# A change to a kernel

A Trainium2 kernel in raw Bass. Each change is traced through the code before it is run; then its result is given, and at the end why.

## The inputs

From the reference program:

~~~python
D_MODEL = 1024
BATCH = 1
SEQ = 512
DEPTH = 1
DEC_BATCH = 8
DEC_SEQ = 4
PAST_LEN = 1024
PAGE_SIZE = 128
HEAD_DIM = 64
FOX_HEADS = 8
DSW_HEADS = 8
FOX_W = FOX_HEADS * HEAD_DIM
DSW_W = DSW_HEADS * HEAD_DIM
DSW_WINDOWS = (128, 512, 2048)
DSW_DILATIONS = (1, 4, 16)
DSW_TAPS = DSW_WINDOWS[0] // DSW_DILATIONS[0] + 1
DSW_MAX_WINDOW = max(DSW_WINDOWS)
FFN_HIDDEN = ((8 * D_MODEL + 3 * 256 - 1) // (3 * 256)) * 256
Q_BLOCK = 128
ROPE_THETA = 10000.0
RMS_EPS = 1e-6
SCALE = HEAD_DIM ** -0.5
FORGET_BIAS_BASE = 2.0
IN_SIZES = (FOX_W, FOX_W, FOX_W, FOX_HEADS, DSW_W, DSW_W, DSW_W, D_MODEL, D_MODEL)
IN_COLS = sum(IN_SIZES)
kernel_name = "fox_dilated_window_hybrid_step"
_drawn_inputs = setup_inputs
def setup_inputs(seed: int = 0) -> dict:
    key = jax.random.key(seed)
    ks = iter(jax.random.split(key, 32))
    f32 = jnp.float32
    def nrm(shape, scale=1.0):
        return scale * jax.random.normal(next(ks), shape, f32)
    n_pages = PAST_LEN // PAGE_SIZE
    n_phys = (5 * DEC_BATCH * n_pages + 3) // 4
    win = min(DSW_MAX_WINDOW, PAST_LEN)
    inp = {}
    inp["x_prompt"] = nrm((BATCH, SEQ, D_MODEL))
    inp["x_sample"] = nrm((DEC_BATCH, DEC_SEQ, D_MODEL))
    inp["cache_k_fox"] = nrm((DEPTH, n_phys, PAGE_SIZE, FOX_HEADS, HEAD_DIM))
    inp["cache_v_fox"] = nrm((DEPTH, n_phys, PAGE_SIZE, FOX_HEADS, HEAD_DIM))
    inp["cache_logf_fox"] = jax.nn.log_sigmoid(
        FORGET_BIAS_BASE + 2.0 * jax.random.uniform(next(ks), (DEPTH, n_phys, PAGE_SIZE, FOX_HEADS), f32)
        + nrm((DEPTH, n_phys, PAGE_SIZE, FOX_HEADS), 0.5))
    inp["state_k_dsw"] = nrm((DEPTH, DEC_BATCH, win, DSW_HEADS, HEAD_DIM))
    inp["state_v_dsw"] = nrm((DEPTH, DEC_BATCH, win, DSW_HEADS, HEAD_DIM))
    inp["page_table"] = jax.random.permutation(next(ks), n_phys)[:DEC_BATCH * n_pages].reshape(
        DEC_BATCH, n_pages).astype(jnp.int32)
    inp["norm1_g"] = 1.0 + nrm((DEPTH, D_MODEL), 0.02)
    inp["w_in"] = nrm((DEPTH, D_MODEL, IN_COLS), D_MODEL ** -0.5)
    inp["b_f"] = FORGET_BIAS_BASE + 2.0 * jax.random.uniform(next(ks), (DEPTH, FOX_HEADS), f32)
    inp["q_norm_fox"] = 1.0 + nrm((DEPTH, HEAD_DIM), 0.02)
    inp["k_norm_fox"] = 1.0 + nrm((DEPTH, HEAD_DIM), 0.02)
    inp["q_norm_dsw"] = 1.0 + nrm((DEPTH, HEAD_DIM), 0.02)
    inp["k_norm_dsw"] = 1.0 + nrm((DEPTH, HEAD_DIM), 0.02)
    inp["w_o_fox"] = nrm((DEPTH, FOX_W, D_MODEL), FOX_W ** -0.5)
    inp["w_o_dsw"] = nrm((DEPTH, DSW_W, D_MODEL), DSW_W ** -0.5)
    inp["w_out"] = nrm((DEPTH, D_MODEL, D_MODEL), D_MODEL ** -0.5)
    inp["norm2_g"] = 1.0 + nrm((DEPTH, D_MODEL), 0.02)
    inp["w_gate"] = nrm((DEPTH, D_MODEL, FFN_HIDDEN), D_MODEL ** -0.5)
    inp["w_up"] = nrm((DEPTH, D_MODEL, FFN_HIDDEN), D_MODEL ** -0.5)
    inp["w_down"] = nrm((DEPTH, FFN_HIDDEN, D_MODEL), FFN_HIDDEN ** -0.5)
    return inp
def setup_inputs(seed=0):
    import zlib
    import numpy as np
    out = dict(_drawn_inputs(seed))
    spreads = {}
    factors = {'cache_logf_fox': 3.939,
     'norm1_g': 2.825,
     'q_norm_fox': 8.0,
     'k_norm_fox': 2.821,
     'q_norm_dsw': 8.0,
     'k_norm_dsw': 3.01,
     'norm2_g': 3.91}
    for name, (base, spread) in spreads.items():
        noise = np.random.default_rng([zlib.crc32(name.encode()), seed]).standard_normal(out[name].shape)
        drawn = base * np.exp(spread * noise) if base else spread * noise
        out[name] = __import__('jax').numpy.asarray(drawn.astype(out[name].dtype))
    for name, factor in factors.items():
        out[name] = (out[name] * factor).astype(out[name].dtype)
    return out
~~~

## The kernel

This version passes the check below. Parts that the changes do not touch are left out, as marked.

~~~python
import concourse.bass as bass
from concourse import mybir
from contextlib import ExitStack
D, TP, DB, DS = 1024, 512, 8, 4
TS = DB * DS
T = TP + TS
HALF = T // 2
KT = D // 128
HD, H = 64, 8
W = H * HD
NPAIR = W // 128
FFN, KF = 2816, 22
PAST, PAGE = 1024, 128
NPG = PAST // PAGE
# ... lines 15 to 17 left out
FOX, DSW = 0, 1
NCH = [NPG + 1, 6]
NALL = NCH[0] + NCH[1]
NKF = 3
KD = KF // 2
PASSES = ((0, 0), (0, 1), (1, 0))
COL_F, COL_G = 3 * W, 3 * W + H + 3 * W
BLOCKS = [W, 0, 3 * W + H + W, 3 * W + H, 2 * W, 3 * W + H + 2 * W]
C_ID, C_MEAN, C_ONE, C_TRI, C_NTRI, C_LC, C_COS, C_SIN, C_DM, C_FM = 0, 128, 256, 384, 512, 1408, 1920, 2240, 2560, 2584
C_END = 2588
def program(nc, x_prompt, x_sample, cache_k, cache_v, cache_lf, state_k, state_v, page_table, norm1_g, w_in, b_f,
# ... lines 29 to 32 left out
    ds = bass.ds
    ctx = ExitStack()
    with ctx:
        ctx.enter_context(nc.allow_non_contiguous_dma(reason="small parameter vectors"))
        names = set()
        def sem(name):
            return ctx.enter_context(nc.semaphore(name))
# ... lines 40 to 48 left out
        def put(shape, at=None, part=128):
            n = 1
            for s in shape:
                n *= s
            if at is None:
                at = cur[0]
                cur[0] += n + -n % 8
            assert at + n <= ARENA, (at, n)
            count[0] += 1
            return shaped(nc.alloc_sbuf_tensor_at(f"buffer{count[0]}", [part, n], f32, offset=arena_at + 4 * at)[:, :], shape)
        def put_r(name, shape, at):
            n = 1
            for s in shape:
                n *= s
            assert at + n <= ARENA, (at, n)
            t = nc.alloc_sbuf_tensor_at(name, [128, n], mybir.dt.float32r, offset=arena_at + 4 * at)
            return shaped(t[:, :], shape)
        cp = put([C_END + 4])
        ident = cp[:, C_ID:C_ID + 128]
        mean1 = cp[:, C_MEAN:C_MEAN + 128]
        ones = cp[:, C_ONE:C_ONE + 128]
        tri = cp[:, C_TRI:C_TRI + 128]
# ... lines 71 to 89 left out
        ssum = put([4, 5, H])
        lfx = put([5, H])
        lfe = put([5, H])
        GRat = cur[0]
        lfa = put([5, H])
# ... lines 95 to 101 stand in the diff
        xT = put([KT, T])
        X2at = cur[0]
        put([2 * KT * T + 96])
# ... lines 105 to 151 stand in the diff
        gr = put([2, T], GRat)
        WSD = put_r("wd_split", [2, 2, KD * 128], Z)
        yT = put([2, T], X2at)
        yst = put([2, 5, 128], X2at + 1088)
        bank = [ctx.enter_context(nc.psum_tensor(f"bank{i}", [128, 512], f32)) for i in range(8)]
        def key_slot(ch):
            return ch % NKF if ch < NCH[0] else NKF + ch - NCH[0]
        def key_rows(ch):
# ... lines 160 to 165 stand in the diff
        lay = lambda a: a.rearrange("l b s h d -> (l b) s (h d)")
        kfp_v, vfp_v, kdp_v, vdp_v = [lay(a)[0].rearrange("(t p) n -> p t n", p=128) for a in (kf_p, vf_p, kd_p, vd_p)]
# ... lines 168 to 179 left out
        c_in, p_in, id_in, g_in, f_in = sem("consts_in"), sem("params_in"), sem("ident_in"), sem("norm1_g_in"), sem("wf_in")
# ... lines 181 to 185 left out
        z_init, eps_ok = sem("zeroed"), sem("eps_laid")
        f_ps, lfx_ok, lfe_ok, lf_ok = sem("f_in_psum"), sem("f_biased"), sem("f_act"), sem("logf_ready")
        wq_in = [sem(f"wqkv_in{s}") for s in range(2)]
        wqh_ok, wql_ok = sem("wqkv_hi"), sem("wqkv_lo")
        xh_ok, uh_ok, ah_ok, al_ok = [sem(n) for n in ("xn_hi", "u_hi", "a_hi", "a_lo")]
        z_ps, z_used = sem("z_in_psum"), sem("z_copied")
        zs_ok, zs_sum, zs_std, zs_inv, row_s, row_ok = [sem("row_" + s) for s in ("squared", "summed", "std", "inverse", "step", "done")]
        tr_ps, tr_a, tr_v = sem("qkT_in_psum"), sem("qkT_copied_act"), sem("qkT_copied_dve")
# ... lines 194 to 200 stand in the diff
            "out_rows", "outT_psum", "outT_ready")]
        vf_in, l_in, vd_in = [sem(s) for s in ("vfox_in", "lfox_in", "vdsw_in")]
        k_in = [sem(f"keys_in{s}") for s in range(NKF + NCH[1])]
        w_in_ = [sem(f"w_in{s}") for s in range(4)]
        wh_ok, wl_ok, prod_ps, g_ok = sem("w_hi"), sem("w_lo"), sem("product_halves"), sem("gate_copied")
        cc_ps, cc_ok = sem("sc_in_psum"), sem("sc_ready")
        kt_ps, kt_a, kt_v, ktq = sem("skT_psum"), sem("skT_act"), sem("skT_dve"), sem("skT_used")
        sc_ps, s1_ok, mp_ok, mt_ps, m_col, dg_ok, mb_ps, sub_ok, sp_ok, sum_ok, so_ps, ri_ok, on_ok, ot_ps, sat_ok = [sem("sa_" + n) for n in (
# ... lines 209 to 221 left out
        def _(sp):
# ... lines 223 to 226 left out
            def shift(b):
                sp.dma_start(kds_v[b, 0:PAST - DS], sk_v[b, DS:PAST]).then_inc(cpy, 16)
                sp.dma_start(vds_v[b, 0:PAST - DS], sv_v[b, DS:PAST]).then_inc(cpy, 16)
            for n in range(12):
# ... lines 231 to 233 left out
                sp.dma_start(WQ[:, n % 2], win_v[:, 4 * kh:4 * kh + 4, BLOCKS[blk]:BLOCKS[blk] + W]).then_inc(wq_in[n % 2], 16)
                if n == 1:
                    sp.dma_start(cp[:, C_MEAN:C_END], cpack[:, C_MEAN:C_END]).then_inc(c_in, 16)
# ... lines 237 to 257 stand in the diff
                    if not (first and ch < NKF):
                        sp.wait_ge(kt_ps, b * NALL + (ch - NKF + 1 if ch >= NKF else ch - 8))
                    if ch < NPG:
                        keys(ch, ck_v[ds(page[ch], 1)].rearrange("a g n -> (a g) n"))
                    else:
                        keys(ch, kfs_v[ds(b, 1)].rearrange("a g n -> (a g) n"), DS)
                for n in range(4):
                    if not first:
                        sp.wait_ge(kt_ps, b * NALL - NCH[1] + n + 1)
                    keys(NCH[0] + n, sk_v[ds(b, 1), 512 + 128 * n:640 + 128 * n].rearrange("a g n -> (a g) n"))
                if not first:
                    sp.wait_ge(kt_ps, b * NALL)
# ... lines 270 to 278 stand in the diff
                sp.dma_start(Vf[0:DS, NPG, :], vfs_v[ds(b, 1)].rearrange("a g n -> (a g) n")).then_inc(vf_in, 16)
                if not first:
                    sp.wait_ge(so_ps, 2 * b)
                for n in range(4):
# ... lines 283 to 291 stand in the diff
                elif m < 4:
                    sp.wait_ge(kt_ps, DB * NALL)
                else:
                    sp.wait_ge(wl_ok, 16 + m - 3)
                for k in range(2):
                    sp.dma_start(ring(m % 4)[:, 4 * k:4 * k + 4], wof_v[k][:, :, m * 128:(m + 1) * 128]).then_inc(w_in_[m % 4], 16)
# ... lines 298 to 306 left out
            with sp.Fori(0, KF // 2) as i:
                for s in range(4):
                    sp.wait_ge(wl_ok, 32 + 4 * i + s - 3)
                    sp.dma_start(ring(s), wg_v[s % 2][:, :, ds((2 * i + s // 2) * 128, 128)]).then_inc(w_in_[s], 32)
            for n in range(2, 16):
                m, kh = n // 2, n % 2
                sp.wait_ge(dl_ok, n - 1)
# ... lines 314 to 321 stand in the diff
            nc.gpsimd.memset(Qs, 0.0).then_inc(z_init, 1)
            nc.gpsimd.memset(lfx, 0.0).then_inc(z_init, 1)
            nc.gpsimd.memset(ssum, 1.0).then_inc(z_init, 1)
            nc.gpsimd.memset(ssq, 1.0).then_inc(pad_ok, 1)
            nc.gpsimd.memset(X2f[:, 2 * KT * T:].bitcast(f32), 0.0).then_inc(pad_ok, 1)
            nc.gpsimd.memset(fT[0:8], 0.0).then_inc(pad_ok, 1)
# ... lines 328 to 330 left out
            pool.dma_start(bf, b_f[0:1, :].to_broadcast([128, H])).then_inc(p_in, 16)
# ... lines 332 to 335 left out
            pool.dma_start(lfs_v.rearrange("b s h -> (b s) h"), lfx[0:TS, 4, :]).then_inc(sts, 16)
            for blk, out_p, out_s in ((0, kfp_v, kfs_v), (2, kdp_v, kds_v)):
# ... lines 338 to 349 stand in the diff
                    pool.dma_start(out_s[:, PAST - DS:PAST, :], vrows[0:TS, 4, k * W:(k + 1) * W]).then_inc(sts, 16)
            pool.wait_ge(tr_a, 8)
            pool.wait_ge(tr_v, 8)
            pool.wait_ge(z_init, 3)
# ... lines 354 to 366 stand in the diff
                nc.gpsimd.memset(t[:, NPG, :], 0.0).then_inc(z_init, 1)
            nc.gpsimd.memset(Vd[:, 5, :], 0.0).then_inc(z_init, 1)
            nc.gpsimd.memset(key_rows(NALL - 1), 0.0).then_inc(z_init, 1)
            pool.wait_ge(rb_ok, 2)
            for n in range(16):
                pool.wait_ge(g_ok, 2 * n + 2)
                nc.gpsimd.tensor_tensor(zg[:, n, :], zg[:, n, :], rstd, ALU.mult).then_inc(zn_ok, 1)
        @block.scalar
        def _(act):
# ... lines 376 to 444 left out
            for k in range(2):
                if k == 0:
                    wq_hi(10)
                for t in range(5):
                    P = PT_[t]
                    act.wait_ge(z_ps, 10 * (4 + k) + 5 + t + 1)
                    nc.scalar.activation(vrows[0:P, t, k * W:(k + 1) * W], bank[t][0:P, :], ACT.Copy, scale=rst[0:P, t:t + 1]).then_inc(z_used, 1)
                if k == 0:
                    wq_hi(11)
            act.wait_ge(cT_ps, 1)
# ... lines 455 to 478 stand in the diff
                    nc.scalar.activation(PP[:, u % 2, 0:N], PP[:, u % 2, 0:N], ACT.Exp, bias=negm[:, u % 4],
                                         accum_out=rs[:, u % 4]).then_inc(p_ok, 1)
                if (u - 1) % 2 == 0 and not (first and u < 1):
                    N = 128 * ((u - 1) // 2 + 1)
                    act.wait_ge(pt_ps, 8 * p + u)
                    nc.scalar.copy(PTs[:, 0, 0:N], bank[2][:, 0:N]).then_inc(pt_a, 1)
# ... lines 485 to 537 stand in the diff
            for m in range(8):
                act.wait_ge(zn_ok, m + 9)
                nc.scalar.activation(zg[:, m:m + 9:8, :], zg[:, m:m + 9:8, :], ACT.Sigmoid).then_inc(sg_ok, 1)
            for m in range(8):
                w_hi(18 + m, (18 + m) % 4)
# ... lines 543 to 599 left out
        def _(dve):
# ... lines 601 to 680 left out
            wq_lo(10)
# ... lines 682 to 725 stand in the diff
                    dve.wait_ge(pt_ps, 8 * p + u)
                    V.tensor_copy(PTs[:, 1, 0:N], bank[3][:, 0:N]).then_inc(pt_v, 1)
                if not (first and u < 2):
# ... lines 729 to 732 left out
                    dve.wait_ge(o_ps, n + 1)
# ... lines 734 to 739 stand in the diff
            for u in range(2):
                step(8, u, DSW, last=True)
            hq = lambda a: a.rearrange("p c (h q) -> p c h q", q=DS)
# ... lines 743 to 760 stand in the diff
                            keysT(b + 1, ch)
                dve.wait_ge(cc_ok, b + 1)
                dve.wait_ge(sc_ps, b + 1)
                sc = hq(bank[2][:, 0:NALL * 32].rearrange("p (c n) -> p c n", n=32))
                V.tensor_tensor(hq(S1)[:, part[0]], sc[:, part[0]], cneg.rearrange("p c (h e) -> p c h e", e=1).to_broadcast([128, NCH[0], H, DS]), ALU.add).then_inc(s1_ok, 1)
                V.tensor_tensor(hq(S1)[:, part[1]], sc[:, part[1]], dmask.rearrange("p c (e q) -> p c e q", e=1).to_broadcast([128, NCH[1], H, DS]), ALU.add).then_inc(s1_ok, 1)
                dve.wait_ge(s1_ok, 3 * b + 1)
                V.tensor_tensor(hq(S1)[:, NPG], hq(S1)[:, NPG], fmask.rearrange("p (a q) -> p a q", a=1).to_broadcast([128, H, DS]), ALU.add).then_inc(s1_ok, 1)
                dve.wait_ge(s1_ok, 3 * b + 3)
                for k in range(2):
                    V.reduce_max(mp[:, 32 * k:32 * k + 32], S1[:, part[k]].rearrange("p c n -> p n c"), AX.X).then_inc(mp_ok, 1)
                keys_next(1)
                dve.wait_ge(mt_ps, b + 1)
                if not last:
                    sums_of_logf(b + 1)
                V.reduce_max(mcol[0:64], bank[5][0:64, 0:128], AX.X).then_inc(m_col, 1)
                dve.wait_ge(m_col, b + 1)
                V.tensor_scalar(dg[0:64], ident[0:64, 0:64], mcol[0:64], None, ALU.mult).then_inc(dg_ok, 1)
                dve.wait_ge(mb_ps, b + 1)
                for k in range(2):
                    V.tensor_tensor(S1[:, part[k]], S1[:, part[k]], bank[5][:, 32 * k:32 * k + 32].rearrange("p (a n) -> p a n", a=1).to_broadcast([128, NCH[k], 32]), ALU.subtract).then_inc(sub_ok, 1)
                keys_next(3)
                dve.wait_ge(sp_ok, b + 1)
# ... lines 784 to 790 stand in the diff
                dve.wait_ge(ri_ok, b + 1)
                for k in range(2):
                    i = V.tensor_scalar(onr[:, k, :], bank[4][:, 128 * k:128 * k + 128], ri[:, k:k + 1], None, ALU.mult)
                i.then_inc(on_ok, 1)
                dve.wait_ge(ot_ps, b + 1)
                for k in range(2):
# ... lines 797 to 811 stand in the diff
            for m in range(8):
                c0, b0 = 16 + m, 4 * (m % 2)
                dve.wait_ge(prod_ps, 2 * c0 + 2)
# ... lines 815 to 887 left out
        def _(pe):
            mm = nc.tensor.matmul
# ... lines 890 to 954 left out
            for u in range(16):
# ... lines 956 to 965 left out
                nc.tensor.transpose(bank[b0 + 1][:, 0:TS], rows[0:TS, blk, 4, c * 128:(c + 1) * 128], ident[0:TS, 0:TS]).then_inc(tr_ps, 1)
            pe.wait_ge(cT_sb, 1)
            for h in range(H):
                if h >= 2:
                    pe.wait_ge(cb_sb, h - 1)
                mm(bank[6 + h % 2][:, :], sel[0:8, h, :], negcT[0:8], start=True, stop=True).then_inc(cb_ps, 1)
# ... lines 972 to 977 stand in the diff
                    N = 128 * (i + 1)
# ... lines 979 to 986 stand in the diff
                    pe.wait_ge(p_ok, n + 1)
# ... lines 988 to 993 left out
                if not (first and u < 2):
# ... lines 995 to 1001 left out
                    for c in range(v // 2 + 1):
                        x = mm(bank[4 + v % 2][:, 0:HD], PTs[:, v % 2, c * 128:(c + 1) * 128], vrows[:, c, hcol:hcol + HD], start=(c == 0), stop=(c == v // 2))
                    x.then_inc(o_ps, 1)
                if (u - 3) % 2 == 1 and not (first and u < 4):
# ... lines 1006 to 1014 stand in the diff
            for u in range(2):
                step(8, u, last=True)
            block_out(7, 3)
            pe.wait_ge(at_ok, 32)
            pe.wait_ge(z_init, 9)
            pe.wait_ge(Qs_ok, 4)
# ... lines 1021 to 1032 left out
            def scores(b, ch):
                pe.wait_ge(kt_v if ch % 2 else kt_a, (7 if ch % 2 else 8) * b + ch // 2 + 1)
                k = 0 if ch < NCH[0] else 1
                for c in range(NPAIR):
# ... lines 1037 to 1058 stand in the diff
                    pe.wait_ge(cc_ok, b)
                mm(bank[5][:, 128:200], ntri[:, 384:512], lfp.rearrange("p c h -> p (c h)"), start=True, stop=False)
                for c in range(NPG):
                    x = mm(bank[5][:, 128 + 8 * (c + 1):200].rearrange("p (c h) -> p c h", h=H), ntri[:, 768:896],
                           lfp[:, c:c + 1, :].to_broadcast([128, NPG - c, H]), start=False, stop=(c == NPG - 1))
                x.then_inc(cc_ps, 1)
            def outputs(b, first):
# ... lines 1066 to 1070 left out
                for k in range(2):
                    pe.wait_ge((vf_in, vd_in)[k], 16 * NCH[k] * (b + 1))
                    for ch in range(NCH[k]):
                        for c in range(NPAIR):
# ... lines 1075 to 1108 stand in the diff
            keys_T(0, 0, True)
            keys_T(0, 1, True)
# ... lines 1111 to 1122 stand in the diff
            def merged(m, s, first):
                pe.wait_ge(wl_ok, 16 + m + 1)
# ... lines 1125 to 1226 left out
    for ch in range(6):
# ... lines 1228 to 1237 left out
def kernel(**inputs):
# ... lines 1239 to 1244 left out
    for name, a in [(n, inputs[n]) for n in _INS] + [("cpack", cpack), ("selin", selin)]:
        a = np.ascontiguousarray(a)
        arrays["in_" + name] = a
        args.append(nc.dram_tensor("in_" + name, a.shape, mybir.dt.from_np(a.dtype), kind="ExternalInput").ap())
# ... lines 1249 to 1251 left out
    for i, shape in enumerate(outs):
        args.append(nc.dram_tensor(f"out_{i}", shape, mybir.dt.float32, kind="ExternalOutput").ap())
# ... lines 1254 to 1256 left out
~~~

## The check

Each version is built for the chip and then run in the instruction-level simulator with its race detector on. The run must end, and the outputs must be finite and agree with the reference within bounds. A version can fail by a data race, a semaphore race, a deadlock, NaN or inf, wrong values, a read of memory that it has not written, or a refusal by the build. The simulator fills memory that was never written with NaN and refuses most reads of bytes that still belong to an earlier tile. The race detector takes semaphore waits and drains, with what follows from them, as order. Queue order serves between TensorE's matmuls and transposes, except in the row-tile case below; on another engine it does not order a compute instruction's write after an earlier compute instruction's read, whatever the distance. It also counts as data races, when nothing orders them, two engines on one PSUM bank and 32-partition quadrant, reads included; two matmuls from different row tiles of one tiling mode into one bank and quadrant; and two Pool instructions in which different Q7 cores both read or both write the same 16 partitions, the cores being counted from each operand's start partition. A wait on an engine's compute instruction covers its earlier compute instructions. Most reads of SBUF or PSUM bytes last written under another tensor's name are refused, padding included.

## Change 1, to the kernel above

~~~diff
--- before.py
+++ after.py
@@ -95,7 +95,6 @@
         negcT = put([TP], part=8)
         Qs = put([2, DB, NPAIR, 2, DS])
         mx = put([4, 1])
-        mx2 = put([4, 1])
         negm = put([4, 1])
         rs = put([4, 1])
         rinv = put([4, 1])
@@ -105,47 +104,47 @@
         X2f = put_r("x_split", [2 * KT * T + 96], X2at)
         X2 = X2f[:, 0:2 * KT * T].rearrange("p (a k n) -> p a k n", a=2, k=KT)
         Z = cur[0]
-        WQ = put([2, 4, W], Z)
-        WQs = put_r("wqkv_split", [2, 2, 4, W], Z + 4096)
-        rows = put([4, 5, W], Z + 12288)
-        xrow = put([5, D], Z + 12288)
-        vrows = put([5, 2 * W], Z + 22528)
-        sq = put([2, T], Z + 27648)
-        sqx = put([D], Z + 27648)
-        rt = put([2, W], Z + 28736)
-        wf = put([KT, H], Z + 29760)
-        xgs = put([KT, TS], Z + 29824)
-        dgx = put([5, 128], Z + 30080)
-        fT = put([640], Z + 30720, part=8)
-        qkT = put([16, T], Z)
-        negc = put([H, TP], Z + 12288)
-        ndiag = put([H, 4, 128], Z + 16384)
-        PP = put([2, TP], Z + 20480)
-        PTs = put([2, TP], Z + 21504)
-        Arow = put([2, 128], Z + 32144)
-        AT = put([2, NPAIR, T], Z + 27792)
+        rows = put([4, 5, W], Z)
+        xrow = put([5, D], Z)
+        WQ = put([2, 4, W], Z + 10240)
+        sq = put([2, T], Z + 14336)
+        sqx = put([D], Z + 14336)
+        rt = put([2, W], Z + 15424)
+        WQs = put_r("wqkv_split", [2, 2, 4, W], Z + 16896)
+        vrows = put([5, 2 * W], Z + 25600)
+        wf = put([KT, H], Z + 30720)
+        xgs = put([KT, TS], Z + 30784)
+        dgx = put([5, 128], Z + 31040)
+        fT = put([640], Z + 31680, part=8)
+        qT = put([2 * NPAIR, T], Z + 16896)
+        AT = put([2, NPAIR, T], Z + 16896)
+        kT = put([2 * NPAIR, T], Z + 21248)
+        negc = put([H, TP], Z + 12544)
+        PP = put([2, TP], Z + 2048)
+        PTs = put([2, TP], Z + 3072)
+        Arow = put([2, 128], Z + 30720)
         WR = put([4, 1024], Z)
         WS = put_r("w_split", [2, 2, 1024], Z + 4096)
         zg = put([16, T], Z + 8192)
-        Vf = put([NCH[0], W], Z + 16896)
-        Vd = put([NCH[1], W], Z + 21504)
-        Kr = put([5, W], Z + 24576)
+        Vf = put([NCH[0], W], Z + 21248)
+        Vd = put([NCH[1], W], Z + 25856)
+        Kr = put([5, W], Z + 28928)
         Kx = put([4, W], Z + 2048)
-        lfp = put([NCH[0], H], Z + 27136)
-        cneg = put([NCH[0], H], Z + 27208)
-        mp = put([128], Z + 27280)
-        mcol = put([1], Z + 27408)
-        dg = put([64], Z + 27416)
-        ps_ = put([2, NPAIR, 32], Z + 27480)
-        ri = put([2], Z + 27736)
-        KTs = put([3, W], Z + 32144)
-        S1 = put([NALL, 32], Z + 33680)
-        Ahl = put_r("a_split", [2, 2 * NPAIR, T], Z + 16896)
+        KTs = put([3, W], Z + 31488)
+        S1 = put([NALL, 32], Z + 33024)
+        lfp = put([NCH[0], H], Z + 33504)
+        cneg = put([NCH[0], H], Z + 33576)
+        mp = put([128], Z + 33648)
+        mcol = put([1], Z + 33776)
+        dg = put([64], Z + 33784)
+        ps_ = put([2, NPAIR, 32], Z + 33848)
+        ri = put([2], Z + 34104)
+        Ahl = put_r("a_split", [2, 2 * NPAIR, T], Z + 21248)
         M2 = put_r("m_split", [2, KT, T], Z + 8192)
-        tg = put([2, T], Z + 25600)
-        sq2 = put([2, T], Z + 26688)
+        tg = put([2, T], Z + 29952)
+        sq2 = put([2, T], Z + 31040)
         std2 = rstd
-        tmpM = put([2, T], Z + 32800)
+        tmpM = put([2, T], Z + 32128)
         Hhl = put_r("h_split", [2, KF, T], Z + 8192)
         sg = put([2, T], Z + 32128)
         tmpH = put([T], Z + 33216)
@@ -160,6 +159,16 @@
             n = key_slot(ch)
             return Kr[:, n, :] if n < 5 else Kx[:, n - 5, :]
         TB = (0, 1, 3)
+        GP = 7
+        HALF_STEPS = [0]
+        for e in (4, 5, 4, 5, 4, 5, 4, 5, 4, 5, 4, 5, 5, 5):
+            HALF_STEPS.append(HALF_STEPS[-1] + e)
+        def half_at(t):
+            return max(e for e in range(2 * GP) if HALF_STEPS[e] <= t)
+        def gate_share(t):
+            e = half_at(t)
+            w, o = HALF_STEPS[e + 1] - HALF_STEPS[e], t - HALF_STEPS[e]
+            return e // 2, 24 * (e % 2) + 24 * o // w, 24 * (e % 2) + 24 * (o + 1) // w
         xp_v = x_prompt[0].rearrange("(t p) n -> p t n", p=128)
         xs_v = x_sample.rearrange("b s n -> (b s) n")
         win_v = w_in[0].rearrange("(k p) n -> p k n", p=128)
@@ -194,7 +203,7 @@
         st_k = sem("rows_stored")
         st_lf = sem("logf_stored")
         sts = sem("sample_rows_stored")
-        cT_ps, cT_sb, cb_ps, cb_sb, nd_ok = sem("cT_in_psum"), sem("cT_ready"), sem("c_in_psum"), sem("negc_ready"), sem("ndiag_ready")
+        cT_ps, cT_sb, cb_ps, cb_sb, st_v = sem("cT_in_psum"), sem("cT_ready"), sem("c_in_psum"), sem("negc_ready"), sem("v_rows_stored")
         Qs_ok = sem("Qs_ready")
         s_ps, s_mx, s_nm, p_ok, pt_ps, pt_a, pt_v, o_ps, r_ok, a_ok, at_ps, at_ok = [sem("pa_" + s) for s in (
             "scores", "max_step", "negmax", "probs", "probsT_psum", "probsT_act", "probsT_dve", "out_psum", "recip",
@@ -237,21 +246,27 @@
                     sp.dma_start(wf, win_v[:, :, COL_F:COL_F + H]).then_inc(f_in, 16)
                 if n % 2 and n >= 3:
                     shift(blk - 1)
+            ring = lambda s: WR[:, s].rearrange("p (k n) -> p k n", n=128)
             sp.wait_ge(p_in, 16 * N_PARAM)
-            sp.wait_ge(sts, 16 * 5)
+            sp.wait_ge(tr_ps, 16)
+            sp.wait_ge(st_k, 16 * 4)
+            for n in range(GP + 1):
+                if n >= 2:
+                    sp.wait_ge(wl_ok, n - 1)
+                sp.dma_start(ring(n % 2), win_v[:, :, COL_G + n * 128:COL_G + (n + 1) * 128]).then_inc(w_in_[n % 2], 32)
+            sp.wait_ge(sts, 16 * 3)
+            sp.wait_ge(st_v, 16 * 2)
             sp.wait_ge(at_ok, 32)
             sp.wait_ge(z_init, 9)
-            ring = lambda s: WR[:, s].rearrange("p (k n) -> p k n", n=128)
-            def pages(b, first):
+            def pages(b, s, first):
                 page = [sp.value_load(ptab[0:1, ds(b * NPG + n, 1)], min_val=0, max_val=n_phys - 1) for n in range(NPG)]
                 if not first:
                     sp.wait_ge(cc_ps, b)
                 sp.dma_start(lfp[0:DS, NPG, :], lfs_v[ds(b, 1)].rearrange("a g n -> (a g) n")).then_inc(l_in, 16)
                 for n in range(NPG):
                     sp.dma_start(lfp[:, n, :], cl_v[ds(page[n], 1)].rearrange("a g n -> (a g) n")).then_inc(l_in, 16)
-                if not first:
-                    sp.wait_ge(wl_ok, 2 * b - 1)
-                sp.dma_start(ring(0), win_v[:, :, ds(COL_G + b * 256, 128)]).then_inc(w_in_[0], 32)
+                sp.wait_ge(wl_ok, GP + b)
+                sp.dma_start(ring(s), win_v[:, :, ds(COL_G + (GP + 1) * 128 + b * 128, 128)]).then_inc(w_in_[s], 32)
                 def keys(ch, src, rows=128):
                     sp.dma_start(key_rows(ch)[0:rows], src).then_inc(k_in[key_slot(ch)], 16)
                 for ch in range(NCH[0]):
@@ -270,9 +285,6 @@
                 keys(NALL - 1, kds_v[ds(b, 1), PAST - DS:PAST].rearrange("a g n -> (a g) n"), DS)
                 keys(NALL - 2, sk_v[ds(b, 1), 0:512].rearrange("a (g r) n -> (a g) r n", r=16)[:, 0:4, :])
                 if not first:
-                    sp.wait_ge(wl_ok, 2 * b)
-                sp.dma_start(ring(1), win_v[:, :, ds(COL_G + b * 256 + 128, 128)]).then_inc(w_in_[1], 32)
-                if not first:
                     sp.wait_ge(so_ps, 2 * b - 1)
                 for n in range(NPG):
                     sp.dma_start(Vf[:, n, :], cv_v[ds(page[n], 1)].rearrange("a g n -> (a g) n")).then_inc(vf_in, 16)
@@ -283,9 +295,11 @@
                     sp.dma_start(Vd[:, n, :], sv_v[ds(b, 1), 512 + 128 * n:640 + 128 * n].rearrange("a g n -> (a g) n")).then_inc(vd_in, 16)
                 sp.dma_start(Vd[:, 4, :], sv_v[ds(b, 1), 0:512].rearrange("a (g r) n -> (a g) r n", r=16)[:, 0:4, :]).then_inc(vd_in, 16)
                 sp.dma_start(Vd[0:DS, 5, :], vds_v[ds(b, 1), PAST - DS:PAST].rearrange("a g n -> (a g) n")).then_inc(vd_in, 16)
-            pages(0, True)
-            with sp.Fori(1, DB) as b:
-                pages(b, False)
+            pages(0, 0, True)
+            with sp.Fori(0, (DB - 2) // 2) as i:
+                for s in (1, 0):
+                    pages(2 * i + 2 - s, s, False)
+            pages(DB - 1, 1, False)
             for m in range(8):
                 if m < 2:
                     sp.wait_ge(wl_ok, 16 + m - 1)
@@ -314,8 +328,9 @@
                 sp.dma_start(WDr[:, kh], wd_v[:, KD * kh:KD * kh + KD, m * 128:(m + 1) * 128]).then_inc(wd_in[kh], 16)
             sp.wait_ge(cpy, 16 * 2 * DB)
             sp.wait_ge(st_k, 16 * 4)
+            sp.wait_ge(st_v, 16 * 2)
             sp.wait_ge(st_lf, 16)
-            sp.wait_ge(sts, 16 * 5)
+            sp.wait_ge(sts, 16 * 3)
         @block.gpsimd
         def _(pool):
             nc.gpsimd.memset(epsc, EPS).then_inc(eps_ok, 1)
@@ -338,12 +353,12 @@
                 pool.wait_ge(row_ok, 5 * blk + 5)
                 pool.dma_start(out_p, rows[:, blk, 0:4, :]).then_inc(st_k, 16)
                 if blk == 0:
-                    pool.dma_start(out_s.rearrange("b s n -> (b s) n"), rows[0:TS, blk, 4, :]).then_inc(sts, 16)
+                    pool.dma_start(out_s.rearrange("b s n -> (b s) n"), rows[0:TS, blk, 4, :]).then_inc(st_k, 16)
                 else:
-                    pool.dma_start(out_s[:, PAST - DS:PAST, :], rows[0:TS, blk, 4, :]).then_inc(sts, 16)
+                    pool.dma_start(out_s[:, PAST - DS:PAST, :], rows[0:TS, blk, 4, :]).then_inc(st_k, 16)
             for k, out_p, out_s in ((0, vfp_v, vfs_v), (1, vdp_v, vds_v)):
                 pool.wait_ge(z_used, 5 * (4 + k) + 5)
-                pool.dma_start(out_p, vrows[:, 0:4, k * W:(k + 1) * W]).then_inc(st_k, 16)
+                pool.dma_start(out_p, vrows[:, 0:4, k * W:(k + 1) * W]).then_inc(st_v, 16)
                 if k == 0:
                     pool.dma_start(out_s.rearrange("b s n -> (b s) n"), vrows[0:TS, 4, k * W:(k + 1) * W]).then_inc(sts, 16)
                 else:
@@ -354,13 +369,11 @@
             for k in range(2):
                 for j in range(2):
                     nc.gpsimd.tensor_copy(Qs[64 * j:64 * j + 64, k, :, :, j, :],
-                                          qkT[64 * j:64 * j + 64, 8 + 4 * k:12 + 4 * k, TP:T].rearrange("p c (b q) -> p b c q", q=DS)).then_inc(Qs_ok, 1)
+                                          qT[64 * j:64 * j + 64, 4 * k:4 * k + 4, TP:T].rearrange("p c (b q) -> p b c q", q=DS)).then_inc(Qs_ok, 1)
             pool.wait_ge(Qs_ok, 4)
-            for h in range(H):
-                pool.wait_ge(cb_sb, h + 1)
-                nc.gpsimd.tensor_tensor(ndiag[:, h], negc[:, h].rearrange("p (c n) -> p c n", n=128),
-                                        tri.rearrange("p (a n) -> p a n", a=1).to_broadcast([128, 4, 128]), ALU.add).then_inc(nd_ok, 1)
             pool.wait_ge(at_ok, 32)
+            pool.wait_ge(st_v, 16 * 2)
+            pool.wait_ge(sts, 16 * 3)
             nc.gpsimd.memset(mp, 0.0).then_inc(z_init, 1)
             nc.gpsimd.memset(ps_, 1.0).then_inc(z_init, 1)
             for t in (Vf, lfp):
@@ -455,24 +468,42 @@
             nc.scalar.copy(negcT[0:8], bank[6][0:8, :]).then_inc(cT_sb, 1)
             for u in range(0, 16, 2):
                 blk, c = u // 4, u % 4
-                dst = qkT[:, 8 * (blk % 2) + 4 * (blk // 2) + c]
+                dst = (kT, qT)[blk % 2][:, 4 * (blk // 2) + c]
                 sc = 1.0 if blk % 2 == 0 else HD ** -0.5
                 act.wait_ge(tr_ps, u + 1)
                 b0 = 2 * (u % 3)
                 nc.scalar.activation(dst[:, 0:TP], bank[b0][:, :], ACT.Copy, scale=sc)
                 nc.scalar.activation(dst[:, TP:T], bank[b0 + 1][:, 0:TS], ACT.Copy, scale=sc).then_inc(tr_a, 1)
-            act.wait_ge(st_k, 16 * 4)
-            act.wait_ge(sts, 16 * 5)
             for h in range(H):
                 act.wait_ge(cb_ps, h + 1)
                 nc.scalar.copy(negc[:, h], bank[6 + h % 2][:, :]).then_inc(cb_sb, 1)
+            def w_hi(c, s, first=False, gates=False):
+                if isinstance(c, int) and c < 16 or gates:
+                    act.wait_ge(w_in_[s], 16 * (c - s) + 32)
+                else:
+                    act.wait_ge(w_in_[s], 8 * (c - s) - 128 + (256 if s < 2 else 0) + 32)
+                if not first:
+                    act.wait_ge(prod_ps, 2 * c - 2)
+                nc.scalar.copy(WS[:, s % 2, 0], WR[:, s]).then_inc(wh_ok, 1)
+            def gate(n, hf, e):
+                act.wait_ge(prod_ps, 2 * n + hf + 1)
+                act.wait_ge(c_in, 16)
+                nc.scalar.copy(zg[:, ds(n, 1), hf * HALF:(hf + 1) * HALF].rearrange("p a n -> p (a n)"),
+                               bank[e][:, 0:HALF]).then_inc(g_ok, 1)
             def outT(p, i):
                 n = 4 * p + i
                 act.wait_ge(at_ps, n + 1)
                 nc.scalar.copy(AT[:, p // 4, p % 4, i * 128:(i + 1) * 128],
-                               bank[6 + i % 2][:, 0:128]).then_inc(at_ok, 1)
+                               bank[6][:, 0:128]).then_inc(at_ok, 1)
+            def gate_parts(t):
+                e = half_at(t)
+                if t and half_at(t - 1) != e:
+                    gate((e - 1) // 2, (e - 1) % 2, 7)
+                if e % 2 == 0 and t == HALF_STEPS[e] + 2:
+                    w_hi(e // 2 + 1, (e // 2 + 1) % 2)
             def step(p, u, first=False, last=False):
                 if not last:
+                    gate_parts(8 * p + u)
                     i = u // 2
                     N = 128 * (i + 1)
                     act.wait_ge(s_nm, 8 * p + u + 1)
@@ -485,53 +516,42 @@
                 if (u - 4) % 2 == 1 and not (first and u < 5):
                     v = (u - 4) % 8
                     outT(p if u >= 4 else p - 1, v // 2)
+            act.wait_ge(st_k, 16 * 4)
+            w_hi(0, 0, True)
             for p in range(8):
                 for u in range(8):
                     step(p, u, first=p == 0)
+            gate(GP - 1, 1, 7)
             for u in (1, 3):
                 outT(7, (u + 4) // 2)
-            def w_hi(c, s, first=False, gates=False):
-                if isinstance(c, int) and c < 16 or gates:
-                    act.wait_ge(w_in_[s], 16 * (c - s) + 32)
-                else:
-                    act.wait_ge(w_in_[s], 8 * (c - s) - 128 + (256 if s < 2 else 0) + 32)
-                if not first:
-                    act.wait_ge(prod_ps, 2 * c - 2)
-                nc.scalar.copy(WS[:, s % 2, 0], WR[:, s]).then_inc(wh_ok, 1)
-            def gate(b, s, hf):
-                act.wait_ge(prod_ps, 4 * b + 2 * s + hf + 1)
-                act.wait_ge(c_in, 16)
-                nc.scalar.copy(zg[:, ds(2 * b + s, 1), hf * HALF:(hf + 1) * HALF].rearrange("p a n -> p (a n)"),
-                               bank[6 + hf][:, 0:HALF]).then_inc(g_ok, 1)
             act.wait_ge(z_init, 9)
             def keysT(b, ch):
                 act.wait_ge(kt_ps, b * NALL + ch + 1)
                 nc.scalar.copy(KTs[:, ch % 3], bank[TB[ch % 3]][:, :]).then_inc(kt_a, 1)
-            def batch(b, first=False, last=False):
+            def batch(b, s, last=False):
                 def keys_next(*chs):
                     for ch in chs:
                         if not last:
                             keysT(b + 1, ch)
-                w_hi(2 * b + 1, 1, first, gates=True)
-                keys_next(0)
-                gate(b, 0, 0)
-                keys_next(2)
+                w_hi(GP + 2 + b, 1 - s, gates=True)
+                keys_next(0, 2)
                 act.wait_ge(sub_ok, 2 * b + 2)
                 nc.scalar.activation(S1, S1, ACT.Exp).then_inc(sp_ok, 1)
-                keys_next(4, 6, 8)
-                gate(b, 0, 1)
-                w_hi(2 * b + 2, 0, gates=True)
-                keys_next(10)
-                gate(b, 1, 0)
-                keys_next(12, 14)
-                gate(b, 1, 1)
-            w_hi(0, 0, True)
+                keys_next(4)
+                gate(GP + 1 + b, 0, 6)
+                keys_next(6, 8, 10, 12, 14)
+                gate(GP + 1 + b, 1, 7)
             for ch in range(0, NALL, 2):
                 keysT(0, ch)
-            batch(0, first=True)
-            with act.Fori(1, DB - 1) as b:
-                batch(b)
-            batch(DB - 1, last=True)
+                if ch == 8:
+                    gate(GP, 0, 6)
+                    w_hi(GP + 1, 0)
+            gate(GP, 1, 7)
+            batch(0, 0)
+            with act.Fori(0, (DB - 2) // 2) as i:
+                for s in (1, 0):
+                    batch(2 * i + 2 - s, s)
+            batch(DB - 1, 1, last=True)
             w_hi(17, 1)
             for k in range(2 * NPAIR):
                 hi(Ahl[:, 0, k], AT[:, k // NPAIR, k % NPAIR], sat_ok, 4 * DB, ah_ok)
@@ -682,44 +702,42 @@
             wq_lo(11)
             for u in range(1, 16, 2):
                 blk, c = u // 4, u % 4
-                dst = qkT[:, 8 * (blk % 2) + 4 * (blk // 2) + c]
+                dst = (kT, qT)[blk % 2][:, 4 * (blk // 2) + c]
                 sc = 1.0 if blk % 2 == 0 else HD ** -0.5
                 dve.wait_ge(tr_ps, u + 1)
                 b0 = 2 * (u % 3)
                 V.tensor_scalar(dst[:, 0:TP], bank[b0][:, :], sc, None, ALU.mult)
                 V.tensor_scalar(dst[:, TP:T], bank[b0 + 1][:, 0:TS], sc, None, ALU.mult).then_inc(tr_v, 1)
-            dve.wait_ge(nd_ok, H)
             dve.wait_ge(cb_sb, H)
+            def w_lo(c, s):
+                dve.wait_ge(wh_ok, c + 1)
+                V.tensor_tensor(WS[:, s % 2, 1], WR[:, s], WS[:, s % 2, 0].bitcast(f32), ALU.subtract).then_inc(wl_ok, 1)
             def step(p, u, kind, first=False, last=False):
                 if not last:
+                    g, t = half_at(8 * p + u), 8 * p + u
+                    if g % 2 == 0 and t == HALF_STEPS[g] + 3:
+                        w_lo(g // 2 + 1, (g // 2 + 1) % 2)
                     i, j, e = u // 2, u % 2, u % 4
                     N = 128 * (i + 1)
                     n = 8 * p + u
                     dve.wait_ge(s_ps, n + 1)
                     if not (first and u < 2):
                         dve.wait_ge(pt_ps, n - 1)
-                    mxs = (14 * p + sum(2 if v >= 2 else 1 for v in range(u))) if kind == FOX else (56 + 8 * (p - 4) + u)
+                    mxs = 16 * p + 2 * u if kind == FOX else 64 + 8 * (p - 4) + u
                     if kind == FOX:
                         h = 2 * p + j
-                        V.tensor_tensor_reduce(PP[:, u % 2, i * 128:N], bank[u % 2][:, i * 128:N],
-                                               ndiag[:, h, i, :],
+                        V.tensor_tensor(bank[u % 2][:, i * 128:N], bank[u % 2][:, i * 128:N], tri, ALU.add).then_inc(s_mx, 1)
+                        mxs = mxs + 1
+                        dve.wait_ge(s_mx, mxs)
+                        V.tensor_tensor_reduce(PP[:, u % 2, 0:N], bank[u % 2][:, 0:N], negc[:, h, 0:N],
                                                1.0, NEG, ALU.add, ALU.max, mx[:, e]).then_inc(s_mx, 1)
                         mxs = mxs + 1
-                        last_mx = mx
-                        if i > 0:
-                            dve.wait_ge(s_mx, mxs)
-                            V.tensor_tensor_reduce(PP[:, u % 2, 0:i * 128], bank[u % 2][:, 0:i * 128],
-                                                   negc[:, h, 0:i * 128],
-                                                   1.0, mx[:, e], ALU.add, ALU.max, mx2[:, e]).then_inc(s_mx, 1)
-                            mxs = mxs + 1
-                            last_mx = mx2
                     else:
                         V.tensor_tensor_reduce(PP[:, u % 2, 0:N], bank[u % 2][:, 0:N], logc[:, (3 - i) * 128:512],
                                                1.0, NEG, ALU.add, ALU.max, mx[:, e]).then_inc(s_mx, 1)
                         mxs = mxs + 1
-                        last_mx = mx
                     dve.wait_ge(s_mx, mxs)
-                    V.tensor_scalar(negm[:, e], last_mx[:, e], -1.0, None, ALU.mult).then_inc(s_nm, 1)
+                    V.tensor_scalar(negm[:, e], mx[:, e], -1.0, None, ALU.mult).then_inc(s_nm, 1)
                 if (u - 1) % 2 == 1 and not (first and u < 1):
                     v = (u - 1) % 8
                     N = 128 * (v // 2 + 1)
@@ -734,6 +752,7 @@
                     if not (first and u < 6):
                         dve.wait_ge(at_ps, (8 * p + u - 2 - v % 2) // 2 - 1)
                     V.tensor_scalar(Arow[:, (v // 2) % 2, 64 * (v % 2):64 * (v % 2) + 64], bank[4 + v % 2][:, 0:HD], rinv[:, v % 4], None, ALU.mult).then_inc(a_ok, 1)
+            w_lo(0, 0)
             for p in range(8):
                 for u in range(8):
                     step(p, u, FOX if p < 4 else DSW, first=p == 0)
@@ -743,18 +762,14 @@
             part = [slice(0, NCH[0]), slice(NCH[0], NALL)]
             def own(k, j):
                 return bank[4][64 * j:64 * j + 64, 128 * k:128 * k + 128].rearrange("p (c x) -> p c x", x=32)[:, :, DS * j:DS * j + DS]
-            def w_lo(c, s):
-                dve.wait_ge(wh_ok, c + 1)
-                V.tensor_tensor(WS[:, s % 2, 1], WR[:, s], WS[:, s % 2, 0].bitcast(f32), ALU.subtract).then_inc(wl_ok, 1)
             dve.wait_ge(z_init, 9)
-            w_lo(0, 0)
             def keysT(b, ch):
                 dve.wait_ge(kt_ps, b * NALL + ch + 1)
                 V.tensor_copy(KTs[:, ch % 3], bank[TB[ch % 3]][:, :]).then_inc(kt_v, 1)
             def sums_of_logf(b):
                 dve.wait_ge(cc_ps, b + 1)
                 V.tensor_copy(cneg, bank[5][:, 128:200].rearrange("p (c h) -> p c h", h=H)).then_inc(cc_ok, 1)
-            def batch(b, last=False):
+            def batch(b, s, last=False):
                 def keys_next(*chs):
                     for ch in chs:
                         if not last:
@@ -784,7 +799,7 @@
                 for k in range(2):
                     V.reduce_sum(ps_[:, k, :, 0:8], S1[:, part[k]].rearrange("p c (a n) -> p a n c", n=8), AX.X).then_inc(sum_ok, 1)
                 keys_next(5)
-                w_lo(2 * b + 1, 1)
+                w_lo(GP + 2 + b, 1 - s)
                 keys_next(7)
                 dve.wait_ge(so_ps, 2 * b + 2)
                 V.reciprocal(ri, bank[5][:, 0:2]).then_inc(ri_ok, 1)
@@ -797,15 +812,16 @@
                     for j in range(2):
                         V.tensor_copy(AT[64 * j:64 * j + 64, k, :, ds(TP + b * DS, DS)], own(k, j)).then_inc(sat_ok, 1)
                 keys_next(9)
-                w_lo(2 * b + 2, 0)
                 keys_next(11, 13)
             sums_of_logf(0)
             for ch in range(1, NALL, 2):
                 keysT(0, ch)
-            batch(0)
-            with dve.Fori(1, DB - 1) as b:
-                batch(b)
-            batch(DB - 1, last=True)
+            w_lo(GP + 1, 0)
+            batch(0, 0)
+            with dve.Fori(0, (DB - 2) // 2) as i:
+                for s in (1, 0):
+                    batch(2 * i + 2 - s, s)
+            batch(DB - 1, 1, last=True)
             w_lo(17, 1)
             for k in range(2 * NPAIR):
                 lo(Ahl[:, 1, k], AT[:, k // NPAIR, k % NPAIR], Ahl[:, 0, k], ah_ok, k + 1, al_ok)
@@ -972,6 +988,27 @@
             pe.wait_ge(tr_a, 8)
             pe.wait_ge(tr_v, 8)
             pe.wait_ge(cb_sb, 8)
+            def gate(s, m, e):
+                hf, p, k = m // 24, m // 8 % 3, m % 8
+                a, b = PASSES[p]
+                x = mm(bank[e][:, 0:HALF], WS[:, s, a, k * 128:(k + 1) * 128], X2[:, b, k, hf * HALF:(hf + 1) * HALF], start=(m % 24 == 0), stop=(m % 24 == 23))
+                if m % 24 == 23:
+                    x.then_inc(prod_ps, 1)
+            def gate_step(t):
+                n, m0, m1 = gate_share(t)
+                for m in range(m0, m1):
+                    if m == 0:
+                        pe.wait_ge(wl_ok, n + 1)
+                    if m % 24 == 0 and (n or m):
+                        pe.wait_ge(g_ok, 2 * n + m // 24)
+                    gate(n % 2, m, 7)
+            def gates(n, s, m0, m1):
+                for m in range(m0, m1):
+                    if m == 0:
+                        pe.wait_ge(wl_ok, n + 1)
+                    if m % 24 == 0:
+                        pe.wait_ge(g_ok, 2 * n + m // 24 - 1)
+                    gate(s, m, 6 + m // 24)
             def step(p, u, first=False, last=False):
                 if not last:
                     i, j = u // 2, u % 2
@@ -979,8 +1016,9 @@
                     n = 8 * p + u
                     if not (first and u < 2):
                         pe.wait_ge(s_nm, n - 1)
-                    mm(bank[u % 2][:, 0:N], qkT[64 * j:64 * j + 64, 8 + p, i * 128:(i + 1) * 128], qkT[64 * j:64 * j + 64, p, 0:N],
+                    mm(bank[u % 2][:, 0:N], qT[64 * j:64 * j + 64, p, i * 128:(i + 1) * 128], kT[64 * j:64 * j + 64, p, 0:N],
                        start=True, stop=True).then_inc(s_ps, 1)
+                    gate_step(n)
                 if not (first and u < 1) and not (last and u > 0):
                     v = (u - 1) % 8
                     n = 8 * p + u - 1
@@ -1006,9 +1044,9 @@
                     block_out(p if u >= 4 else p - 1, ((u - 3) % 8) // 2, first)
             def block_out(p, i, first=False):
                 pe.wait_ge(a_ok, 8 * p + 2 * i + 2)
-                if not (first and i < 2):
-                    pe.wait_ge(at_ok, 4 * p + i - 1)
-                nc.tensor.transpose(bank[6 + i % 2][:, 0:128], Arow[:, i % 2, :], ident).then_inc(at_ps, 1)
+                if not (first and i < 1):
+                    pe.wait_ge(at_ok, 4 * p + i)
+                nc.tensor.transpose(bank[6][:, 0:128], Arow[:, i % 2, :], ident).then_inc(at_ps, 1)
             for p in range(8):
                 for u in range(8):
                     step(p, u, first=p == 0)
@@ -1037,22 +1075,6 @@
                     x = mm(bank[2][:, ch * 32 + c * 8:ch * 32 + c * 8 + 8], KTs[:, ch % 3, c * 128:(c + 1) * 128],
                            Qs[:, k, ds(b, 1), c].rearrange("p a j q -> p (a j q)"), start=True, stop=True)
                 return x
-            def gate_wait(b, s, hf, first):
-                if hf == 0:
-                    pe.wait_ge(wl_ok, 2 * b + s + 1)
-                if not (first and s == 0):
-                    pe.wait_ge(g_ok, 4 * b + 2 * s + hf - 1)
-            def gate(s, n):
-                hf, p, k = n // 24, n // 8 % 3, n % 8
-                a, b = PASSES[p]
-                x = mm(bank[6 + hf][:, 0:HALF], WS[:, s, a, k * 128:(k + 1) * 128], X2[:, b, k, hf * HALF:(hf + 1) * HALF], start=(n % 24 == 0), stop=(n % 24 == 23))
-                if n % 24 == 23:
-                    x.then_inc(prod_ps, 1)
-            def gates(b, n0, n1, first):
-                for n in range(n0, n1):
-                    if n % 24 == 0:
-                        gate_wait(b, n // 48, n // 24 % 2, first)
-                    gate(n // 48, n % 48)
             def sums_of_logf(b, first=False):
                 pe.wait_ge(l_in, 16 * 9 * (b + 1))
                 if not first:
@@ -1075,34 +1097,34 @@
                             x = mm(bank[4][32 * c:32 * c + 8, 128 * k:128 * k + 128], S1[:, ch + k * NCH[0], 8 * c:8 * c + 8],
                                    (Vf, Vd)[k][:, ch, 128 * c:128 * c + 128], start=(ch == 0), stop=(ch == NCH[k] - 1))
                     x.then_inc(so_ps, 1)
-            def batch(b, first=False, last=False):
+            def batch(b, s, first=False, last=False):
+                g = GP + 1 + b
                 if not last:
                     sums_of_logf(b + 1)
                     keys_T(b + 1, 0, False)
                     keys_T(b + 1, 1, False)
-                gates(b, 0, 16, first)
+                gates(g, s, 0, 12)
                 pe.wait_ge(mp_ok, 2 * b + 2)
                 nc.tensor.transpose(bank[5][:, 0:128], mp, ident).then_inc(mt_ps, 1)
-                gates(b, 16, 24, first)
+                gates(g, s, 12, 18)
                 pe.wait_ge(dg_ok, b + 1)
                 mm(bank[5][:, 0:64], ones[0:64], dg[0:64], start=True, stop=True).then_inc(mb_ps, 1)
                 for ch in range(NALL):
                     if not last and ch + 2 < NALL:
                         keys_T(b + 1, ch + 2, False)
                     if ch < 7:
-                        gates(b, 24 + 2 * ch, 26 + 2 * ch, first)
+                        gates(g, s, 18 + 2 * ch, 20 + 2 * ch)
                     else:
-                        gates(b, 64 + 4 * (ch - 7), 68 + 4 * (ch - 7), first)
+                        gates(g, s, 40 + ch - 7, 41 + ch - 7)
                     if not last:
                         x = scores(b + 1, ch)
                     if ch == 6:
                         outputs(b, first)
-                        gates(b, 38, 52, first)
+                        gates(g, s, 32, 40)
                         pe.wait_ge(on_ok, b + 1)
                         for k in range(2):
                             x = nc.tensor.transpose(bank[4][:, k * 128:(k + 1) * 128], onr[:, k, :], ident)
                         x.then_inc(ot_ps, 1)
-                        gates(b, 52, 64, first)
                 if not last:
                     x.then_inc(sc_ps, 1)
             sums_of_logf(0, True)
@@ -1111,12 +1133,14 @@
             for ch in range(NALL):
                 if ch + 2 < NALL:
                     keys_T(0, ch + 2, True)
+                gates(GP, GP % 2, 3 * ch, 3 * ch + (3 if ch < NALL - 1 else 6))
                 x = scores(0, ch)
             x.then_inc(sc_ps, 1)
-            batch(0, first=True)
-            with pe.Fori(1, DB - 1) as b:
-                batch(b)
-            batch(DB - 1, last=True)
+            batch(0, 0, first=True)
+            with pe.Fori(0, (DB - 2) // 2) as i:
+                for s in (1, 0):
+                    batch(2 * i + 2 - s, s)
+            batch(DB - 1, 1, last=True)
             pe.wait_ge(sat_ok, 4 * DB)
             pe.wait_ge(g_ok, 4 * DB)
             pe.wait_ge(al_ok, 2 * NPAIR)
~~~

### Trace

1. Hunks in order.
- Buffers: `mx2` goes; the Z arena is re-laid; `qkT` splits into `qT` and `kT`; `ndiag` goes; `AT` takes `qT`'s offset.
- `GP = 7`, `HALF_STEPS`, `half_at`, `gate_share` are added.
- `nd_ok` goes and `st_v` comes.
- SP: eight gate weight loads before attention, then one per batch; batches run as 0, pairs (1,2)…(5,6), 7.
- Pool: sample K stores move to `st_k`, prompt V stores to `st_v`; the `ndiag` adds go; two waits are added.
- ACT: `w_hi` and `gate` run inside attention; `outT` uses bank 6 only.
- DVE: `tri` is added in PSUM, then one reduce; `w_lo` runs inside attention.
- PE: `gate_step` into bank 7, `block_out` into bank 6, `gates` with one chunk per batch.

2. Layout (offsets from Z, in words). Early: rows 0–10240, WQ –14336, sq –15424, rt –16448, WQs 16896–25088, vrows 25600–30720, wf, xgs and dgx to 31680, fT –32320. Only `xrow` and `sqx` share, as intended. Attention: WR slots 0 and 1 0–2048, PP –3072, PTs –4096, WS –8192, zg 8192–16896, negc 12544–16640, qT 16896–21248, kT –25600. Does zg hit negc? zg[8] starts at 8192+8·544 = 12544, so zg[0..7] lie below it; chunks 0–6 are stored in attention and chunk 7 after it. The highest end is ri, 34106, below the old S1 end of 34160, and Z itself falls by 8 words. Space closes.

3. `AT` over `qT`: can an output land on a query still needed? AT[p//4, p%4] is at 544·p, exactly qT[p], and block i covers the same 128 columns. Scores read query block i only at u = 2i and 2i+1. `outT` waits `at_ps`, which follows `a_ok` of 8p+2i+2, thus both heads' scores. Columns TP:T are read by Pool into Qs, and DVE writes them as AT only after `z_init` 9, which follows `pool.wait_ge(Qs_ok, 4)`. Each byte read as qT was last written as qT.

4. Who clears the rows bytes? K stores now give `st_k` 2·2·16 = 64. SP waits `tr_ps` 16 and `st_k` 64 before filling WR. ACT waits `st_k` 64 before `w_hi(0, 0, True)`. DVE does `w_lo(0, 0)` first, which waits `wh_ok` 1, so its PP writes follow the stores as well. PE's transposes precede `cb_ps` 8, which ACT has waited for.

5. qT and kT over WQs: ACT and DVE write after `tr_ps`, and the QKV products precede the transposes on PE; ACT has also waited block 5's `z_ps`. negc lies over WQ, sq and rt; ACT writes it after `cb_ps`, behind the transposes of finished rows. The row code using sq and rt is left out, but the finished rows those transposes read come from it.

6. vrows under Vf, Vd and Kr: stores give `st_v` 32, and `sts` gets lfs, vfs, vds = 48. SP waits both plus `at_ok` 32 and `z_init` 9 (3+2+2+1+1). Pool waits `at_ok`, `st_v` and `sts` before its memset of Vf's last chunk at 25344–25856. Arow, inside Kr, was read by PE before `at_ok` 32. Sample K outputs reloaded as keys are covered by `st_k` 64.

7. DVE mask: `V.tensor_tensor(bank[u % 2]…, tri, ALU.add)` has one PSUM and one SBUF input and writes fp32 to PSUM, which the Trainium skill's PSUM page allows. The reduce waits `s_mx` at mxs+1. Count: 16p+2u, two each; p=3, u=7 ends at 64; DSW starts at 64+8(p−4)+u. PE refills the bank after `s_nm` n−1, behind the reduce. mx[e] is rewritten four steps later, after an `s_ps` that followed the older `s_nm`. The sum negc+score+tri is the old value reordered. `tri` comes in the same DMA as `logc`, which DVE reads in DSW; DVE's own `c_in` wait is in left-out lines.

8. Attention gates. HALF_STEPS: six pairs of 9 plus 10 = 64; `half_at(63)` = 13 (start 59). Is each half complete in time? t=0–3 does m 0–23, so `prod_ps` = 1; at t=4 ACT stores it, waiting for 1, and PE at m=24 waits `g_ok` 1. At t=9, chunk 1, PE waits `wl_ok` 2 and `g_ok` 2; DVE did `w_lo(1,1)` at t=3, after ACT's `w_hi` at t=2. At t=59, half 13 waits `g_ok` 13. After t=63 ACT's `gate(6,1,7)` waits `prod_ps` 14. ACT reaching step t needs PE only through t−1, so PE stopped inside step t cannot close a cycle.

9. Weight slots: load n waits `wl_ok` n−1, meaning `w_lo(n−2)` is done. `w_hi(c)` waits w_in 16(c−s)+32: c=7, s=1 gives 128, four loads. WS slot reuse waits `prod_ps` 2c−2, so chunk c−2 is finished. `w_hi`/`w_lo` reach c=7 in attention.

10. Bank 6 single: `block_out(p,i)` waits `at_ok` 4p+i, all earlier blocks. At the tail, (7,2) waits 30, given at p=7, u=7; (7,3) waits 31, given by ACT's `outT(7, 2)`. The gate group in bank 7 sees no foreign `start`; bank 6 has no gate until `at_ok` 32.

11. Sample prologue: chunk 7 uses slot 1; m runs 3·ch, ending 42–48. m=0 goes to bank 6, m=24 waits `g_ok` 14, which frees bank 7. Half 0 ends at ch=7. ACT after `keysT(0, 8)` waits 15, having already copied the keys that PE needs up to there. `w_hi(8,0)` waits w_in 160 (loads 0,2,4,6,8); SP issues load 8 after `wl_ok` 7, before its keys.

12. Batches: 0; i=0 gives b=1 (s=1), b=2 (s=0); i=2 gives 5, 6; then 7 (s=1). Chunk 8+b has parity s. PE counts: 0–12–18, then 18–32 over ch 0–6, 32–40, then eight singles to 48. Bank 6 waits `g_ok` 2g−1, bank 7 waits 2g. ACT stores half 0 after keys 4; PE finishes that half at ch=2, right after transposing key 4, so no cycle. `w_hi(9+b)` needs SP's load in pages(b+1), gated by `cc_ps` b+1 and `wl_ok` 8+b, both earlier. Batch 7: `w_hi(16,0)` wants 288 = 8·32 plus two 16s of the first output weight; SP issues those after `wl_ok` 15. Total `g_ok` is 32 = 4·DB.

13. Later buffers: Ahl 21248–29952 sits clear of AT and tg; it overlies Vf, Vd and part of Kr, and is written after `sat_ok` 32, behind PE's last reads. tg, sq2 and tmpM run 29952–33216 without overlap; the consumers are in left-out lines but follow the Ahl products.

14. Two `pages` in one loop body mean more `value_load` registers; the printed lines show no limit. No fault was found. The riskiest new access is AT written over live qT, closed by `at_ps` following both heads' scores; next is chunk 7's first half into bank 6, closed by `at_ok` 32. The forecast is a pass.

Verdict before the run: it passes the check (chance of passing: 82 in 100).

### Result

The version passed the check. It also gave the right result on a Trainium2 chip.

## Why change 1 passed

A near version failed with a data race:

~~~text
RaceCondition: Single-core race (core 0)
WRITE(buffer46_97) without proper synchronization with prior op READ(buffer32_82) that updates v_rows_stored to 16, but this WRITE only waited on v_rows_stored >= 0. The prior op is SDMA packets on SWDGE queue 0 (qPoolDynamic) engines 0,1,2,3,4,5,6,7,8,9,10,11,12,13,14,15 (#14 on engine 0).
Prior Instruction I-1350 :  PL DMACopy wait:S[z_copied]>=25 out=[dt.float32@out_3_set:[[512, 128], [65536, 4], [1, 512]]] in=[dt.float32@buffer32_82_set:[[5120, 128], [1024, 4], [1, 512]]] queue=qPoolDynamic mode=Copy oob_is_err=True cce_op=AluOpType.bypass single_packet=False ant_dge_precooked=False  update:S[v_rows_stored]+=16
[cut]
~~~

From that version to this one:

~~~diff
--- before.py
+++ after.py
@@ -373,4 +373,6 @@
             pool.wait_ge(Qs_ok, 4)
             pool.wait_ge(at_ok, 32)
+            pool.wait_ge(st_v, 16 * 2)
+            pool.wait_ge(sts, 16 * 3)
             nc.gpsimd.memset(mp, 0.0).then_inc(z_init, 1)
             nc.gpsimd.memset(ps_, 1.0).then_inc(z_init, 1)
~~~

The break could come easily where `Vf` and `Vd` lie over `vrows`. Offsets from Z: `vrows` 25600–30720, the last chunk of `Vf` 25344–25856, `Vd[:, 5, :]` 28416–28928.

Pool issues the stores out of `vrows` and later clears those chunks itself. The DMA page's ordering comes from the completion semaphore, so issuing both from Pool orders nothing. In the kernel before the change, ACT's `act.wait_ge(st_k, 16 * 4)`, when `st_k` counted the V stores, and its wait on `sts` stood ahead of `negc`, so `at_ok` 32 implied the stores were done. The change counts prompt V stores on `st_v`, which ACT never waits for, so `at_ok` no longer covers them.

The near version lacks `pool.wait_ge(st_v, 16 * 2)` and the `sts` wait. Its message reports a write to buffer46 that waited only for `v_rows_stored >= 0`, against I-1350's read of buffer32. Counting `put` calls from `vrows` as 32 makes `Vf` 46. SP's loads of `Vf` do wait for `st_v` 32, so the writer is Pool's `memset(t[:, NPG, :], 0.0)`, the one printed write to `Vf` without that wait; the repair adds waits on Pool alone. Count 32 covers the second store too, which `Vd[:, 5, :]` also meets. The sample rows, 29696–30720, lie outside both memsets; a version with the `st_v` wait alone was not run.

The trace in hindsight. The forecast was right. Step 6 decided it: it names both Pool waits before "its memset of Vf's last chunk at 25344–25856", the access that raced in the near version. It does not mention that Pool's memset of `Vd[:, 5, :]` falls on `vrows` bytes as well, and step 14 ranked other accesses as riskier. Step 1's "eight gate weight loads before attention" is loose: as step 9 has it, load n waits for `wl_ok` n−1, so loads 3 to 7 wait for `w_lo` calls made inside attention.

Steps 5, 7 and 13 leaned in part on left-out lines: the row code, DVE's `c_in` wait and the later consumers. Step 14 left the registers for two `pages` in one loop body open. The passing build and run settle these for this version.

To carry over. When a change moves a DMA store to a new semaphore, or drops another engine's wait on it, list every later write over the stored bytes, those by the issuing engine included, and check that each still follows from the full completion count.
